# Filler matmuls on the tensor engine between the router, the slot numbering and the expert phase

A Trainium2 kernel in Tile, reviewed for correctness before it was run.

## The reference

~~~python
import math
import jax, jax.numpy as jnp
from jax import lax
import numpy as np
D_MODEL = 1024
BATCH = 1
SEQ = 512
DEPTH = 1
N_ATTN_HEADS = 8
SUB_HEAD_DIM = 64
V_HEAD_DIM = 2 * SUB_HEAD_DIM
ATTN_WIDTH = N_ATTN_HEADS * V_HEAD_DIM
ROPE_THETA = 10000.0
Q_BLOCK = 128
LAMBDA_BASE = 0.8
LAMBDA_AMP = 0.6
LAMBDA_RATE = 0.3
LRU_WIDTH = 1024
LRU_BLOCKS = 8
LRU_BLOCK_DIM = LRU_WIDTH // LRU_BLOCKS
CONV_WIDTH = 4
CONV_PAD_LEFT = (CONV_WIDTH - 1) // 2
CONV_PAD_RIGHT = CONV_WIDTH - 1 - CONV_PAD_LEFT
LRU_C = 8.0
N_DIRECTIONS = 2
N_GATED_BRANCHES = 2
PROJ_WIDTH = 3 * ATTN_WIDTH + 2 * LRU_WIDTH + N_GATED_BRANCHES * D_MODEL
SPLIT_POINTS = (ATTN_WIDTH, 2 * ATTN_WIDTH, 3 * ATTN_WIDTH,
                3 * ATTN_WIDTH + LRU_WIDTH, 3 * ATTN_WIDTH + 2 * LRU_WIDTH)
N_GROUPS = 4
EXPERTS_PER_GROUP = 4
N_EXPERTS = N_GROUPS * EXPERTS_PER_GROUP
TOP_K_IN_GROUP = 2
EXPERT_HIDDEN = 512
TOKEN_BLOCK = 128
RMS_EPS = 1e-6
kernel_name = "hybrid_diffattn_rglru_hmoe_encoder"
def rms_norm(x, gain):
    xf = x.astype(jnp.float32)
    y = xf * lax.rsqrt(jnp.mean(xf * xf, axis=-1, keepdims=True) + RMS_EPS)
    return (y * gain.astype(jnp.float32)).astype(x.dtype)
def lambda_init_fn(layer_idx):
    return LAMBDA_BASE - LAMBDA_AMP * math.exp(-LAMBDA_RATE * layer_idx)
def rope_tables(seq, dim):
    pos = jnp.arange(seq, dtype=jnp.float32)
    inv_freq = ROPE_THETA ** (-jnp.arange(0, dim, 2, dtype=jnp.float32) / dim)
    ang = pos[:, None] * inv_freq[None, :]
    return jnp.cos(ang), jnp.sin(ang)
def apply_rope(x, cos, sin):
    xf = x.astype(jnp.float32)
    x1, x2 = jnp.split(xf, 2, axis=-1)
    c = cos[None, :, None, None, :]
    s = sin[None, :, None, None, :]
    return jnp.concatenate([x1 * c - x2 * s, x1 * s + x2 * c], axis=-1).astype(x.dtype)
def diff_attention(q, k, v, lam):
    B, S, H, _, dh = q.shape
    scale = dh ** -0.5
    n_blk = S // Q_BLOCK
    qb = q.reshape(B, n_blk, Q_BLOCK, H, 2, dh).transpose(1, 0, 2, 3, 4, 5)
    def one_block(q_blk):
        s = jnp.einsum('bqhcd,bkhcd->bhcqk', q_blk, k,
                       preferred_element_type=jnp.float32) * scale
        p = jax.nn.softmax(s, axis=-1)
        p_diff = p[:, :, 0] - lam * p[:, :, 1]
        return jnp.einsum('bhqk,bkhd->bqhd', p_diff.astype(v.dtype), v)
    out = lax.map(one_block, qb)
    return out.transpose(1, 0, 2, 3, 4).reshape(B, S, H, v.shape[-1])
def centred_depthwise_conv(x, w, b):
    y = lax.conv_general_dilated(
        x, w[:, None, :], window_strides=(1,),
        padding=[(CONV_PAD_LEFT, CONV_PAD_RIGHT)],
        dimension_numbers=('NWC', 'WIO', 'NWC'),
        feature_group_count=x.shape[-1])
    return y + b
def block_diag_linear(x, w, b):
    B, S, C = x.shape
    xb = x.reshape(B, S, LRU_BLOCKS, LRU_BLOCK_DIM)
    y = jnp.einsum('bsnd,nde->bsne', xb, w)
    return y.reshape(B, S, C) + b
def rg_lru(x, w_a, b_a, w_i, b_i, lam_param, reverse):
    r = jax.nn.sigmoid(block_diag_linear(x, w_a, b_a).astype(jnp.float32))
    i = jax.nn.sigmoid(block_diag_linear(x, w_i, b_i).astype(jnp.float32))
    log_a = -LRU_C * r * jax.nn.softplus(-lam_param.astype(jnp.float32))
    a = jnp.exp(log_a)
    mult = jnp.sqrt(-jnp.expm1(2.0 * log_a))
    u = mult * (i * x.astype(jnp.float32))
    def combine(c1, c2):
        a1, b1 = c1
        a2, b2 = c2
        return a1 * a2, a2 * b1 + b2
    _, h = lax.associative_scan(combine, (a, u), axis=1, reverse=reverse)
    return h.astype(x.dtype)
def hierarchical_moe(h, w_group, b_group, w_er, b_er, w_gate, w_up, w_down):
    B, S, D = h.shape
    N = B * S
    xt = h.reshape(N, D)
    g_logits = (xt @ w_group + b_group).astype(jnp.float32)
    g_prob = jax.nn.softmax(g_logits, axis=-1)
    g_sel = jnp.argmax(g_logits, axis=-1)
    g_w = jnp.take_along_axis(g_prob, g_sel[:, None], axis=-1)
    e_logits = (xt @ w_er + b_er).astype(jnp.float32).reshape(N, N_GROUPS, EXPERTS_PER_GROUP)
    e_sel_logits = jnp.take_along_axis(e_logits, g_sel[:, None, None], axis=1)[:, 0]
    top_val, top_idx = lax.top_k(e_sel_logits, TOP_K_IN_GROUP)
    top_w = jax.nn.softmax(top_val, axis=-1) * g_w
    expert_id = g_sel[:, None] * EXPERTS_PER_GROUP + top_idx
    combine_w = jnp.sum(jax.nn.one_hot(expert_id, N_EXPERTS, dtype=jnp.float32)
                        * top_w[..., None], axis=1)
    n_blk = S // TOKEN_BLOCK
    xb = h.reshape(B, n_blk, TOKEN_BLOCK, D).transpose(1, 0, 2, 3).reshape(n_blk, B * TOKEN_BLOCK, D)
    cb = combine_w.reshape(B, n_blk, TOKEN_BLOCK, N_EXPERTS).transpose(1, 0, 2, 3)
    cb = cb.reshape(n_blk, B * TOKEN_BLOCK, N_EXPERTS).astype(h.dtype)
    def expert_block(args):
        xs, cs = args
        a = jnp.einsum('nd,edf->nef', xs, w_gate)
        u = jnp.einsum('nd,edf->nef', xs, w_up)
        hid = jax.nn.silu(a) * u * cs[:, :, None]
        return jnp.einsum('nef,efd->nd', hid, w_down)
    y = lax.map(expert_block, (xb, cb))
    y = y.reshape(n_blk, B, TOKEN_BLOCK, D).transpose(1, 0, 2, 3)
    return y.reshape(B, S, D)
def setup_inputs(seed: int = 0) -> dict:
    key = jax.random.key(seed)
    ks = jax.random.split(key, 32)
    f32 = jnp.float32
    nrm = lambda k, shape, scale: jax.random.normal(k, shape, f32) * scale
    gain = lambda k, shape: jnp.ones(shape, f32) + 0.02 * jax.random.normal(k, shape, f32)
    a_c = jax.random.uniform(ks[16], (DEPTH, N_DIRECTIONS, LRU_WIDTH), f32, 0.9, 0.999)
    a_base = a_c ** (1.0 / LRU_C)
    lru_lambda = jnp.log(a_base) - jnp.log1p(-a_base)
    return {
        "x": jax.random.normal(ks[0], (BATCH, SEQ, D_MODEL), f32),
        "norm1_gain": gain(ks[1], (DEPTH, D_MODEL)),
        "w_in": nrm(ks[2], (DEPTH, D_MODEL, PROJ_WIDTH), D_MODEL ** -0.5),
        "b_gates": nrm(ks[3], (DEPTH, N_GATED_BRANCHES * D_MODEL), 0.02),
        "q_norm_gain": gain(ks[4], (DEPTH, SUB_HEAD_DIM)),
        "k_norm_gain": gain(ks[5], (DEPTH, SUB_HEAD_DIM)),
        "lambda_q1": nrm(ks[6], (DEPTH, SUB_HEAD_DIM), 0.1),
        "lambda_k1": nrm(ks[7], (DEPTH, SUB_HEAD_DIM), 0.1),
        "lambda_q2": nrm(ks[8], (DEPTH, SUB_HEAD_DIM), 0.1),
        "lambda_k2": nrm(ks[9], (DEPTH, SUB_HEAD_DIM), 0.1),
        "attn_subln_gain": gain(ks[10], (DEPTH, V_HEAD_DIM)),
        "w_attn_o": nrm(ks[11], (DEPTH, ATTN_WIDTH, D_MODEL), ATTN_WIDTH ** -0.5),
        "conv_w": nrm(ks[12], (DEPTH, CONV_WIDTH, LRU_WIDTH), CONV_WIDTH ** -0.5),
        "conv_b": nrm(ks[13], (DEPTH, LRU_WIDTH), 0.02),
        "lru_wa": nrm(ks[14], (DEPTH, N_DIRECTIONS, LRU_BLOCKS, LRU_BLOCK_DIM, LRU_BLOCK_DIM), LRU_BLOCK_DIM ** -0.5),
        "lru_ba": nrm(ks[15], (DEPTH, N_DIRECTIONS, LRU_WIDTH), 0.02),
        "lru_wi": nrm(ks[17], (DEPTH, N_DIRECTIONS, LRU_BLOCKS, LRU_BLOCK_DIM, LRU_BLOCK_DIM), LRU_BLOCK_DIM ** -0.5),
        "lru_bi": nrm(ks[18], (DEPTH, N_DIRECTIONS, LRU_WIDTH), 0.02),
        "lru_lambda": lru_lambda,
        "w_lru_o": nrm(ks[19], (DEPTH, LRU_WIDTH, D_MODEL), LRU_WIDTH ** -0.5),
        "w_out": nrm(ks[20], (DEPTH, D_MODEL, D_MODEL), D_MODEL ** -0.5),
        "norm2_gain": gain(ks[21], (DEPTH, D_MODEL)),
        "w_group_router": nrm(ks[22], (DEPTH, D_MODEL, N_GROUPS), D_MODEL ** -0.5),
        "b_group_router": nrm(ks[23], (DEPTH, N_GROUPS), 0.01),
        "w_expert_router": nrm(ks[24], (DEPTH, D_MODEL, N_EXPERTS), D_MODEL ** -0.5),
        "b_expert_router": nrm(ks[25], (DEPTH, N_EXPERTS), 0.01),
        "w_expert_gate": nrm(ks[26], (DEPTH, N_EXPERTS, D_MODEL, EXPERT_HIDDEN), D_MODEL ** -0.5),
        "w_expert_up": nrm(ks[27], (DEPTH, N_EXPERTS, D_MODEL, EXPERT_HIDDEN), D_MODEL ** -0.5),
        "w_expert_down": nrm(ks[28], (DEPTH, N_EXPERTS, EXPERT_HIDDEN, D_MODEL), EXPERT_HIDDEN ** -0.5),
    }
def reference(x, norm1_gain, w_in, b_gates, q_norm_gain, k_norm_gain,
              lambda_q1, lambda_k1, lambda_q2, lambda_k2, attn_subln_gain, w_attn_o,
              conv_w, conv_b, lru_wa, lru_ba, lru_wi, lru_bi, lru_lambda, w_lru_o,
              w_out, norm2_gain, w_group_router, b_group_router,
              w_expert_router, b_expert_router, w_expert_gate, w_expert_up, w_expert_down):
    B, S, D = x.shape
    cos, sin = rope_tables(S, SUB_HEAD_DIM)
    for l in range(DEPTH):
        lam_init = lambda_init_fn(l)
        h = rms_norm(x, norm1_gain[l])
        proj = jnp.einsum('bsd,dc->bsc', h, w_in[l])
        q, k, v, lru_x, lru_g, gate_pre = jnp.split(proj, SPLIT_POINTS, axis=-1)
        q = q.reshape(B, S, N_ATTN_HEADS, 2, SUB_HEAD_DIM)
        k = k.reshape(B, S, N_ATTN_HEADS, 2, SUB_HEAD_DIM)
        v = v.reshape(B, S, N_ATTN_HEADS, V_HEAD_DIM)
        q = apply_rope(rms_norm(q, q_norm_gain[l]), cos, sin)
        k = apply_rope(rms_norm(k, k_norm_gain[l]), cos, sin)
        lam = (jnp.exp(jnp.sum(lambda_q1[l].astype(jnp.float32) * lambda_k1[l].astype(jnp.float32)))
               - jnp.exp(jnp.sum(lambda_q2[l].astype(jnp.float32) * lambda_k2[l].astype(jnp.float32)))
               + lam_init)
        o = diff_attention(q, k, v, lam)
        o = rms_norm(o, attn_subln_gain[l]) * (1.0 - lam_init)
        attn_d = jnp.einsum('bsc,cd->bsd', o.reshape(B, S, ATTN_WIDTH), w_attn_o[l])
        xr = centred_depthwise_conv(lru_x, conv_w[l], conv_b[l])
        h_fwd = rg_lru(xr, lru_wa[l, 0], lru_ba[l, 0], lru_wi[l, 0], lru_bi[l, 0], lru_lambda[l, 0], False)
        h_bwd = rg_lru(xr, lru_wa[l, 1], lru_ba[l, 1], lru_wi[l, 1], lru_bi[l, 1], lru_lambda[l, 1], True)
        y_lru = (h_fwd + h_bwd) * jax.nn.gelu(lru_g)
        lru_d = jnp.einsum('bsc,cd->bsd', y_lru, w_lru_o[l])
        g_attn, g_lru = jnp.split(jax.nn.sigmoid(gate_pre + b_gates[l]), N_GATED_BRANCHES, axis=-1)
        merged = g_attn * attn_d + g_lru * lru_d
        x = x + jnp.einsum('bsd,de->bse', merged, w_out[l])
        h2 = rms_norm(x, norm2_gain[l])
        x = x + hierarchical_moe(h2, w_group_router[l], b_group_router[l],
                                 w_expert_router[l], b_expert_router[l],
                                 w_expert_gate[l], w_expert_up[l], w_expert_down[l])
    return x
_drawn_inputs = setup_inputs
def setup_inputs(seed=0):
    import zlib
    import numpy as np
    out = dict(_drawn_inputs(seed))
    spreads = {}
    factors = {'b_gates': 5.03,
     'q_norm_gain': 4.467,
     'k_norm_gain': 3.01,
     'lambda_q1': 3.072,
     'lambda_k2': 8.0,
     'attn_subln_gain': 3.174,
     'lru_ba': 46.858,
     'lru_bi': 32.984,
     'b_group_router': 18.377,
     'b_expert_router': 18.553,
     'norm2_gain': 3.695}
    for name, (base, spread) in spreads.items():
        noise = np.random.default_rng([zlib.crc32(name.encode()), seed]).standard_normal(out[name].shape)
        drawn = base * np.exp(spread * noise) if base else spread * noise
        out[name] = __import__('jax').numpy.asarray(drawn.astype(out[name].dtype))
    for name, factor in factors.items():
        out[name] = (out[name] * factor).astype(out[name].dtype)
    return out
~~~

## The kernel before

This version passed the check below.

Parts that the change does not touch are left out, as marked.

~~~python
import math
from contextlib import ExitStack
import numpy as np
import concourse.bass as bass
import concourse.tile as tile
from concourse import bass_utils, mybir
from concourse._compat import with_exitstack
F32 = mybir.dt.float32
F32R = mybir.dt.float32r
BF16 = mybir.dt.bfloat16
U32 = mybir.dt.uint32
I32 = mybir.dt.int32
AF = mybir.ActivationFunctionType
ALU = mybir.AluOpType
AX = mybir.AxisListType
P = 128
D = 1024
S = 512
KD = D // P
NT = S // P
NH = 8
EPS = 1e-6
LAM_INIT = 0.8 - 0.6 * math.exp(-0.3 * 0)
N_EXP = 16
HID = 512
CAP = 104
NR = -(-S // CAP)
RAW = 3
GATES = ((4, 7), (), (4, 7), (1, 3, 5, 7))
RAW1 = 8
HOLD = 4
SOON = 2
EARLY = 1
P0 = 2
BEHIND = 29
FIRST = 3
HEAD = 18000
VALUES = 2500
LGATES = 13500
TURN = 1500
LOGITS = 1500
ROWS = S + P
PP = {}
_o = 0
for _n, _w in (("g1", 8), ("convw", 32), ("convb", 8), ("ba", 16), ("bi", 16), ("lam", 16),
               ("bg", 16), ("sub", 1), ("g2c", 8)):
    PP[_n] = (_o, _o + _w)
    _o += _w
NPP = _o
RW = {}
_o = 0
for _n, _w in (("qg", 64), ("kg", 64), ("lq1", 64), ("lk1", 64), ("lq2", 64), ("lk2", 64), ("g2", 1024), ("rb", 20)):
    RW[_n] = (_o, _o + _w)
    _o += _w
NRW = _o
CS = {}
_o = 0
for _n, _w in (("ident", P), ("tok", NT * 4), ("slot", 1), ("nslot", 1), ("beat", 32),
               ("cos", NT * 32), ("sin", NT * 32), ("tri", P), ("iota", P)):
    CS[_n] = (_o, _o + _w)
    _o += _w
NCS = _o
NCS0, NCS1 = CS["cos"][0], CS["tri"][0]
def _constants():
    c = np.zeros((P, NCS), np.float32)
    p = np.arange(P)
    def put(n, v):
        c[:, CS[n][0]:CS[n][1]] = np.asarray(v, np.float32).reshape(P, -1)
    put("ident", np.eye(P))
    put("tri", p[:, None] < p[None, :])
    put("iota", np.broadcast_to(p[None, :] + 1, (P, P)))
# ... lines 72 to 92 left out
def hybrid_layer(ctx, tc, x, w_in, w_ao, w_lo, w_out, w_lg, w_rt, w_eg, w_eu, w_ed, pp, rw, cst, out):
    nc = tc.nc
    PE, ACT, DVE, POOL = nc.tensor, nc.scalar, nc.vector, nc.gpsimd
    mm = PE.matmul
    def f(ap):
        return ap.bitcast(F32)
    const = ctx.enter_context(tc.tile_pool(name="const", bufs=1))
    par = ctx.enter_context(tc.tile_pool(name="par", bufs=1))
    keep = ctx.enter_context(tc.tile_pool(name="keep", bufs=1))
    wraw = ctx.enter_context(tc.tile_pool(name="wraw", bufs=RAW))
    wspl = ctx.enter_context(tc.tile_pool(name="wspl", bufs=4))
    psp = ctx.enter_context(tc.tile_pool(name="psp", bufs=1, space=bass.MemoryType.PSUM))
    dram = ctx.enter_context(tc.tile_pool(name="dscr", bufs=1, space=bass.MemoryType.DRAM))
    def pj(name):
        return psp.tile([P, 512], F32, tag="J", name=name, bufs=2)
    def pss(name):
        return psp.tile([P, 512], F32, tag="S", name=name, bufs=3)
    def pm(name, dt=F32):
        return psp.tile([P, 512], dt, tag="M", name=name, bufs=3)
    C = const.tile([P, NCS0], F32, name="cst_sb")
    nc.gpsimd.dma_start(C, cst[:, 0:NCS0])
    PPt = const.tile([P, NPP], F32, name="pp_sb")
    nc.gpsimd.dma_start(PPt, pp)
    NRW1 = RW["g2"][0]
    n1 = tc.alloc_tile_pool(name="n1", bufs=1, side="right")
    R1 = n1.tile([P, NRW1], F32, name="rw_sb")
    nc.gpsimd.dma_start(R1, rw[0:1, 0:NRW1].broadcast_to([P, NRW1]))
    T1 = n1.tile([P, NCS1 - NCS0], F32, name="cst_tab")
# ... lines 121 to 128 left out
    def unit(tag, shape, dt, name):
        pool, n = places[tag]
        return pool.tile(shape, dt, tag=tag, name=name, bufs=n)
    ident = cs("ident")
    mhalf = const.tile([P, 32], F32, name="mhalf")
    POOL.memset(mhalf, -0.5)
# ... lines 135 to 140 left out
    def load_split(src, name, behind=()):
        hs, ls_ = [], []
        for i in range(2):
            t = wraw.tile([P, 1024], F32, tag="raw", name=f"{name}_r{i}")
            nc.sync.dma_start(t, src[:, i * 1024:(i + 1) * 1024])
            hi = wspl.tile([P, 1024], F32R, tag="whi", name=f"{name}_h{i}")
            lo = wspl.tile([P, 1024], F32R, tag="wlo", name=f"{name}_l{i}")
            with ExitStack() as order:
                for ins in behind[i:i + 1]:
                    order.enter_context(tc.issue_after(ins))
                split(hi, lo, t)
            hs += [hi[:, q * 256:(q + 1) * 256] for q in range(4)]
            ls_ += [lo[:, q * 256:(q + 1) * 256] for q in range(4)]
        return hs, ls_
    def mm3(ps, wh, wl, ah, al, first=True, last=True):
        mm(ps, wh, ah, start=first, stop=False)
        mm(ps, wh, al, start=False, stop=False)
        return mm(ps, wl, ah, start=False, stop=last)
    hmp = ctx.enter_context(tc.tile_pool(name="hm", bufs=1))
    hT = [hmp.tile([P, KD, S], F32R, tag=f"hm{i}", name=f"hT{i}") for i in range(2)]
    xs = n1.tile([P, NT, D], F32, name="xs")
    for t in range(NT):
        nc.sync.dma_start(xs[:, t], x[t * P:(t + 1) * P])
    st1 = n1.tile([P, 3, NT], F32, name="st1")
    sqj = n1.tile([P, D], F32, name="sqj")
    for t in range(NT):
# ... lines 167 to 169 left out
        if t < NT - 2:
            DVE.tensor_scalar(xs[:, t], xs[:, t], st1[:, 2, t:t + 1], None, op0=ALU.mult)
    with tc.issue_after(lms.ins):
        for t in range(NT - 2, NT):
            for c in range(2 if t == NT - 1 else 1):
# ... lines 175 to 177 left out
    for k in range(KD):
        ps = pm(f"hps{k}")
        for t in range(NT):
            PE.transpose(ps[:, t * P:(t + 1) * P], xs[:, t, k * P:(k + 1) * P], ident)
        la = ACT.activation(hT[0][:, k], ps, AF.Copy, scale=g1[:, k:k + 1])
        if k == 2:
# ... lines 184 to 186 left out
    for i_ in (la, ld, lpw):
        par_order.enter_context(tc.issue_after(i_.ins))
    hb = par.tile([P, 64], F32, name="hb")
    DVE.tensor_scalar(hb[:, 0:16], prm("ba"), 0.5, None, op0=ALU.mult)
    DVE.tensor_scalar(hb[:, 16:32], prm("bi"), 0.5, None, op0=ALU.mult)
    DVE.tensor_scalar(hb[:, 32:48], prm("bg"), 0.5, None, op0=ALU.mult)
    sp = n1.tile([P, 8, 16], F32, name="sp")
# ... lines 194 to 210 left out
    sp2 = par.tile([P, 2, 16], F32, name="sp2")
# ... lines 212 to 214 left out
    lt = n1.tile([P, 2, 64], F32, name="lt")
    ls = par.tile([P, 4], F32, name="ls")
# ... lines 217 to 222 left out
    NEGLAM = ls[:, 3:4]
    rope = unit("rope", [P, 4, NT, 64], F32, "rope")
    kg8 = n1.tile([P, 64], F32, name="kg8")
    POOL.tensor_scalar(kg8, row("kg"), 8.0, None, op0=ALU.mult)
# ... lines 227 to 237 left out
    subg = par.tile([P, 1], F32, name="subg")
# ... lines 239 to 244 left out
    def go_on(last, n):
# ... lines 246 to 248 left out
        for h in due:
            held.remove(h)
            with tc.issue_after(last.ins):
                h[1]()
    def proj_T(ps, w, cb, act):
# ... lines 254 to 257 left out
    def proj_N(ps, w, t, act):
        for k in range(KD):
            a, b = act[0][:, k, t * P:(t + 1) * P], act[1][:, k, t * P:(t + 1) * P]
            mm(ps, a, w[0][k], start=(k == 0), stop=False)
            mm(ps, a, w[1][k], start=False, stop=False)
            last = mm(ps, b, w[0][k], start=False, stop=(k == KD - 1))
            go_on(last, 3 * 256)
    gat = tc.alloc_tile_pool(name="gat", bufs=1)
    gT = gat.tile([P, KD, S], F32, name="gT")
    h2d = dram.tile([ROWS, D], F32, name="h2d")
    zt = gT[:, KD - 2:KD].rearrange("p k s -> p (k s)")
    with tc.issue_after(lpw.ins):
        POOL.memset(zt, 0.0)
        nc.gpsimd.dma_start(h2d[S:ROWS], zt)
        nc.gpsimd.dma_start(out[S:ROWS], zt)
    yp = tc.alloc_tile_pool(name="yl", bufs=1)
    yG = [yp.tile([P, 2, S], F32, tag=f"y{j}", name=f"yG{j}") for j in range(4)]
    yT = [[None] * 4, [None] * 4]
    lp = tc.alloc_tile_pool(name="lru", bufs=1, side="right", reuse_waits="tile")
    xpt = [lp.tile([P, S + 3], F32, name=f"xp{i}") for i in range(2)]
# ... lines 278 to 291 left out
    def gate_chunk(i, dst):
        for p_ in gate_pieces(i, dst):
            p_()
    def y_chunk(j, behind=()):
        wy = load_split(w_in[16 + j], f"wy{j}", behind)
        for cb in range(2):
# ... lines 298 to 300 left out
    def lru_front(j):
        wx = load_split(w_in[12 + j], f"wx{j}")
        wgr = wraw.tile([P, 1024], F32, tag="raw", name=f"wgr{j}")
        nc.sync.dma_start(wgr, w_lg[j])
        wgh = wspl.tile([P, 1024], F32R, tag="whi", name=f"wgh{j}")
        wgl = wspl.tile([P, 1024], F32R, tag="wlo", name=f"wgl{j}")
        split(wgh, wgl, wgr)
        ua = []
        tz = lp.tile([P, 4, S], F32, tag="tz", name=f"tz{j}", bufs=2)
        tu = lp.tile([P, 4, S], F32, tag="tu", name=f"tu{j}", bufs=2)
        for cb in range(2):
# ... lines 312 to 316 left out
            xr = lp.tile([P, S], F32, tag="xr", name=f"xr{c}", bufs=2)
# ... lines 318 to 320 left out
            xrh = lp.tile([P, S], F32R, tag="xrh", name=f"xrh{c}")
            xrl = lp.tile([P, S], F32R, tag="xrl", name=f"xrl{c}")
            split(xrh, xrl, xr)
            def lru_gates(cb=cb, c=c, xr=xr, xrh=xrh, xrl=xrl):
                for d in range(2):
# ... lines 326 to 332 left out
                    av = lp.tile([P, S], F32, tag=f"av{cb}{d}", name=f"av{c}_{d}", bufs=2)
# ... lines 334 to 341 left out
    def lru_back(j, ua, tz, tu):
# ... lines 343 to 356 left out
        for i in range(2):
            if i and j < 3:
                yT[i][j] = unit(f"u{j}", [P, 2, S], F32R, f"yT{i}{j}")
            else:
                yT[i][j] = yp.tile([P, 2, S], F32R, tag=f"yl{j}" if i else f"y{j}", name=f"yT{i}{j}")
# ... lines 362 to 381 left out
    late = ctx.enter_context(tc.tile_pool(name="late", bufs=1, side="right", reuse_waits="tile"))
# ... lines 383 to 386 left out
    rbr = late.tile([P, 20], F32, name="rbr")
    wrt = late.tile([P, KD, 20], F32, name="wrt")
    at = tc.alloc_tile_pool(name="att", bufs=1, side="right", reuse_waits="tile")
    class Pair:
        pass
    def qk_half(pr, qi, tp):
        j = pr.j
        if tp == 0:
            pr.w = load_split(w_in[4 * qi + j], f"wqk{qi}{j}")
            pr.qr[qi] = unit("qr", [P, NT, 256], F32, f"qr{qi}{j}")
            pr.ss = at.tile([P, NT, 4], F32, tag="ss", name=f"ss{qi}{j}", bufs=2)
        qr, ss = pr.qr[qi], pr.ss
        ps = pj(f"qps{qi}{j}{tp}")
        for t2 in range(2):
            proj_N(ps[:, t2 * 256:(t2 + 1) * 256], pr.w, 2 * tp + t2, hT)
        tsl = slice(2 * tp, 2 * tp + 2)
        sq = at.tile([P, S], F32, tag="tmp", bufs=2, name=f"sq{qi}{j}{tp}")
# ... lines 404 to 409 left out
        t2t = at.tile([P, 2, 4, 64], F32, tag="tmp", bufs=2, name=f"t2{qi}{j}{tp}")
        rs_ = at.tile([P, 8], F32, tag="rk", bufs=2, name=f"rk{qi}{j}{tp}")
# ... lines 412 to 421 left out
    def v_half(pr, tp):
        j = pr.j
        if tp == 0:
            pr.w = load_split(w_in[8 + j], f"wv{j}")
            pr.vhl = {}
        vhl = unit("vb" if tp else "va", [P, 2, 2, 256], F32R, f"vhl{j}{tp}")
        ps = pj(f"vps{j}{tp}")
        for t2 in range(2):
            proj_N(ps[:, t2 * 256:(t2 + 1) * 256], pr.w, 2 * tp + t2, hT)
# ... lines 431 to 434 left out
    def stack(pr, hh, qi):
        j = pr.j
        ps = pm(f"tps{qi}{j}{hh}")
        for t in range(NT):
            PE.transpose(ps[:, t * P:(t + 1) * P], pr.qr[qi][:, t, hh * P:(hh + 1) * P], ident)
        names = ("q",) if qi == 0 else ("k0", "k1")
        st = [unit(n, [P, 2, S], F32R, f"st_{n}{j}{hh}") for n in names]
        for s in range(2):
            own, oth = slice(64 * s, 64 * s + 64), slice(64 - 64 * s, 128 - 64 * s)
# ... lines 444 to 456 left out
    def scores(pr, hh, t):
        h = 2 * pr.j + hh
        if t == 0:
            pr.s0s[hh] = at.tile([P, NT], F32, tag="s0s", name=f"s0s{h}", bufs=2)
            pr.on[hh] = at.tile([P, NT, P], F32, tag="on", name=f"on{h}", bufs=2)
        mx = at.tile([P, 6], F32, tag="mx", name=f"mx{h}{t}", bufs=3)
        ee = unit("ee", [P, 2, S], F32, f"ee{h}{t}")
        for c in range(2):
            ps = pss(f"sps{h}{t}{c}")
            q = pr.st[hh, 0, c, 0][:, t * P:(t + 1) * P]
            mm(ps, q, pr.st[hh, 1, c, 0], start=True, stop=False)
            l = mm(ps, q, pr.st[hh, 1, c, 1], start=False, stop=True)
            go_on(l, 2 * 512)
            DVE.tensor_reduce(mx[:, c:c + 1], ps, axis=AX.X, op=ALU.max, negate=True)
            ACT.activation(ee[:, c], ps, AF.Exp, bias=mx[:, c:c + 1],
                           accum_out=(pr.s0s[hh][:, t:t + 1] if c == 0 else mx[:, 3:4]))
        return mx, ee
    def apply_v(pr, hh, t, mx, ee):
# ... lines 475 to 477 left out
        DVE.scalar_tensor_tensor(ee[:, 0], ee[:, 1], mx[:, 5:6], ee[:, 0], op0=ALU.mult, op1=ALU.add)
        pt = pm(f"pps{h}{t}")
        for kb in range(NT):
            PE.transpose(pt[:, kb * P:(kb + 1) * P], ee[:, 0, kb * P:(kb + 1) * P], ident)
        PT = unit("PT", [P, 2, S], F32R, f"PT{h}_{t}")
        split(PT[:, 0], PT[:, 1], pt)
        def outputs():
            po = pm(f"ops{h}{t}")
            for i in range(2):
                for kb in range(NT):
                    mm(po[:, 0:256], PT[:, i, kb * P:(kb + 1) * P], pr.vhl[kb // 2][:, kb % 2, hh],
                       start=(kb == 0 and i == 0), stop=(kb == NT - 1 and i == 1))
            ACT.copy(pr.on[hh][:, t], po[:, P:256])
            DVE.tensor_tensor(pr.on[hh][:, t], pr.on[hh][:, t], po[:, 0:P], op=ALU.add)
            if t == NT - 1:
                finish_head(pr, hh)
        held.append([VALUES, outputs])
    def finish_head(pr, hh):
        h = 2 * pr.j + hh
        on, s0s = pr.on[hh], pr.s0s[hh]
        so = at.tile([P, 3, NT], F32, tag="so", name=f"so{h}", bufs=2)
        sj = at.tile([P, P], BF16, tag="sj", name=f"sj{h}")
# ... lines 500 to 505 left out
        def turn():
            pt = pm(f"otp{h}")
            for t in range(NT):
                PE.transpose(pt[:, t * P:(t + 1) * P], on[:, t], ident)
            if pr.j < 3:
                ACT.activation(oT[pr.j][:, hh], pt, AF.Copy, scale=subg)
            else:
                hi, lo = new_o(h)
                ACT.activation(hi, pt, AF.Copy, scale=subg)
                DVE.scalar_tensor_tensor(lo, pt, subg, f(hi), op0=ALU.mult, op1=ALU.subtract)
        held.append([HEAD, turn])
    oS = {}
    def new_o(h):
        o = unit(("qr", "qr", "va", "vb", "q", "k0", "k1", "ee")[h], [P, 2, S], F32R, f"o{h}")
        oS[h] = o[:, 0], o[:, 1]
        return oS[h]
# ... lines 522 to 526 left out
    def lru_out(i):
        w = load_split(w_lo[i], f"wlo{i}")
        for cb in range(2):
            j = 2 * i + cb
            ps = pj(f"lps{j}")
            proj_T(ps, w, cb, lambda i_, k: yT[i_][k // 2][:, k % 2])
            DVE.scalar_tensor_tensor(gT[:, j], gT[:, j], 1.0, ps, op0=ALU.add, op1=ALU.mult)
# ... lines 534 to 552 left out
    yp.release()
    oT = [unit(f"u{j}", [P, 2, S], F32, f"oT{j}") for j in range(3)]
    gap = tc.alloc_tile_pool(name="ga", bufs=1, reuse_waits="tile")
    gA = gap.tile([P, KD, S], F32, name="gA")
    gates = [p_ for i in range(4) for p_ in gate_pieces(i, gA)]
    for j in range(4):
# ... lines 559 to 562 left out
        if nxt:
            for n, p_ in zip((0, 1, 2, 3, 5, 6), pieces(nxt)):
                beside[n].append(p_)
            beside[5].append(lambda: stack(nxt, 0, 0))
            beside[6].append(lambda: stack(nxt, 0, 1))
            for n in GATES[j]:
                beside[n].append(gates.pop(0))
        else:
            for n, h in ((2, 0), (2, 1), (3, 2), (4, 3), (5, 4), (6, 5)):
                beside[n].append(lambda h=h: split_o(h))
            for n in GATES[j]:
                beside[n].append(gates.pop(0))
        steps = [(hh, t) for hh in range(2) for t in range(NT)]
        sm = {0: scores(pr, *steps[0])}
# ... lines 577 to 585 left out
    mT = [hmp.tile([P, KD, S], F32R, tag=f"hm{i}", name=f"mT{i}") for i in range(2)]
    for i in range(4):
        w = load_split(w_ao[i], f"wao{i}")
        for cb in range(2):
            j = 2 * i + cb
            ps = pj(f"aps{j}")
            proj_T(ps, w, cb, lambda i_, k: oS[k][i_])
            DVE.scalar_tensor_tensor(gA[:, j], gA[:, j], 1.0, ps, op0=ALU.add, op1=ALU.mult)
# ... lines 594 to 598 left out
    gat.release()
    mraw1 = ctx.enter_context(tc.tile_pool(name="mraw1", bufs=1, side="right", reuse_waits="tile"))
    places["mr"] = mraw1, RAW1 - 3
    places["h2"] = mraw1, 2
    places["sq"] = mraw1, 1
    places["y2"] = mraw1, 1
    x2 = [unit(tag, [P, D], F32, f"x2_{tag}") for tag in ("u0", "u1", "u2", "rope")]
    h2 = {}
    x2Ts = unit("sq", [P, 2, 512], F32, "x2Ts")
    npost = [0]
    for t in range(NT):
        nc.gpsimd.dma_start(x2[t], x[t * P:(t + 1) * P])
    ms = ctx.enter_context(tc.tile_pool(name="ms", bufs=1, side="right", reuse_waits="tile"))
    rp = tc.alloc_tile_pool(name="router", bufs=1, side="right", reuse_waits="tile")
    st2 = rp.tile([P, 5, NT], F32, name="st2")
    rs = st2[:, 4]
    lg = rp.tile([P, NT, 5, 4], F32, name="lg")
    lg1 = rp.tile([P, NT, 20], F32, name="lg1")
    goh = rp.tile([P, NT, 4], F32, name="goh")
    cnt = rp.tile([P, NT, 5, 4], F32, name="cnt")
    o1 = rp.tile([P, NT, 16], F32, name="o1")
    sqj2 = unit("y2", [P, 512], BF16, "sqj2")
    sel = ms.tile([P, NT, 16], BF16, name="sel")
    rank = ms.tile([P, NT, 16], F32, name="rank")
    rt = ms.tile([P, 2, P], F32, name="rt")
    nc.gpsimd.dma_start(rt, cst[:, NCS1:NCS].rearrange("p (c i) -> p c i", c=2))
    tri = rp.tile([P, P], BF16, name="tri")
    DVE.tensor_copy(tri, rt[:, 0])
    ones = rp.tile([P, P], BF16, name="ones")
    DVE.memset(ones, 1.0)
    V = ms.tile([P, NT, 16, 10], BF16, name="V")
    DVE.tensor_copy(V[:, :, :, 0:4], _bc(cs("tok").rearrange("p (t c) -> p t c", t=NT), 2, 16))
    iota, slot, nslot = rt[:, 1], cs("slot"), cs("nslot")
    def post(t, part, c0, c1, then, eng=None):
        n = c1 - c0
        sq_ = ACT.activation(sqj2[:, 0:n], x2[t][:, c0:c1], AF.Square, accum_out=st2[:, part, t:t + 1])
        pt = pm(f"x2ps{t}{part}")
        for k in range(n // P):
            PE.transpose(pt[:, k * P:(k + 1) * P], x2[t][:, c0 + k * P:c0 + (k + 1) * P], ident)
        x2T = x2Ts[:, npost[0] % 2, 0:n]
        npost[0] += 1
        c_ = ACT.copy(x2T, pt[:, 0:n])
        def logits():
            pl = pss(f"lps2{t}{part}")
            for k in range(n // P):
                mm(pl[:, 0:20], x2T[:, k * P:(k + 1) * P], wrt[:, c0 // P + k], start=(k == 0), stop=(k == n // P - 1))
            return then(pl[:, 0:20])
        held.append([LOGITS, logits])
        return c_.ins
    def residual(t, ps, c0, c1):
        xsl = x2[t][:, c0:c1]
        DVE.tensor_tensor(xsl, xsl, ps, op=ALU.add)
    def scaled(eng, t, c0, c1):
        i = t // 2, c0 // 512
        if c0 % 512 == 0 and t % 2 == 0:
            h2[i] = unit("h2", [P, 2, 512], F32, f"h2_{t}{c0}")
        half = h2[i][:, t % 2]
        i_ = eng.tensor_tensor(half[:, c0 % 512:(c1 - 1) % 512 + 1], x2[t][:, c0:c1], g2r[:, c0:c1], op=ALU.mult)
        if c1 % 512 == 0:
            nc.sync.dma_start(h2d[t * P:(t + 1) * P, c1 - 512:c1], half)
        return i_.ins
    def post_a(t):
        scaled(POOL, t, 0, 512)
        post(t, 0, 0, 512, lambda pl: DVE.tensor_copy(lg1[:, t], pl))
    def post_b(t):
        scaled(POOL, t, 512, 768)
        post(t, 1, 512, 768, lambda pl: DVE.tensor_tensor(lg1[:, t], lg1[:, t], pl, op=ALU.add))
        DVE.scalar_tensor_tensor(st2[:, 3, t:t + 1], st2[:, 0, t:t + 1], D * EPS, st2[:, 1, t:t + 1],
                                 op0=ALU.add, op1=ALU.add)
    for i in range(3):
        w = load_split(w_out[i], f"wo{i}")
        for tp in range(2):
            ps = pj(f"wops{i}{tp}")
            for t2 in range(2):
                proj_N(ps[:, t2 * 256:(t2 + 1) * 256], w, 2 * tp + t2, mT)
            for t in (2 * tp, 2 * tp + 1):
                residual(t, ps[:, (t % 2) * 256:(t % 2 + 1) * 256], i * 256, (i + 1) * 256)
                if i:
                    held.append([TURN, lambda t=t, i=i: (None, post_a, post_b)[i](t)])
    beat = _bc(cs("beat").rearrange("p (i j) -> p i j", i=4), 1, 5)
    pr = pss("rank")
    def route(t):
        l_ = lg[:, t]
        bt = rp.tile([P, 5, 4, 8], F32, tag="bt", name=f"bt{t}")
        DVE.tensor_tensor(bt[:, :, :, 0:4], _bc(l_, 2, 4), _bc(l_, 3, 4), op=ALU.is_ge)
        DVE.tensor_tensor(bt[:, :, :, 4:8], _bc(l_, 2, 4), _bc(l_, 3, 4), op=ALU.is_gt)
        DVE.tensor_tensor(bt, bt, beat, op=ALU.mult)
        DVE.tensor_reduce(cnt[:, t], bt, axis=AX.X, op=ALU.add)
        DVE.tensor_scalar(goh[:, t], cnt[:, t, 0], 0.5, None, op0=ALU.is_lt)
        sel_ = DVE.scalar_tensor_tensor(sel[:, t].rearrange("p (g e) -> p g e", g=4), cnt[:, t, 1:5], 1.5, _bc(goh[:, t], 2, 4),
                                 op0=ALU.is_lt, op1=ALU.mult)
        DVE.scalar_tensor_tensor(o1[:, t].rearrange("p (g e) -> p g e", g=4), cnt[:, t, 1:5], 0.5, _bc(goh[:, t], 2, 4),
                                 op0=ALU.is_lt, op1=ALU.mult)
        block = pr[:, 16 * t:16 * (t + 1)]
        mm(block, tri, sel[:, t], start=(t == 0), stop=True)
        rank_(t)
        block = pr[:, 16 * (t + 1):16 * (t + 2)]
        for u in range(t + 1):
            mm(block, ones, sel[:, u], start=(u == 0), stop=(t == NT - 1 and u == t))
        return sel_.ins
    def rank_(t):
        DVE.scalar_tensor_tensor(rank[:, t], pr[:, 16 * t:16 * (t + 1)], 1.0, sel[:, t], op0=ALU.add, op1=ALU.mult)
    class Slots:
        def __init__(self, e, r, pool, n):
            self.e, self.r, self.pool, self.n = e, r, pool, n
            self.M = pool.tile([P, NT, CAP], BF16, tag="M", name=f"M{e}_{r}", bufs=3)
            self.ps = pm(f"slt{e}_{r}")
            self.sums = pool.tile([CAP, 4], F32, tag="svt", name=f"svt{e}_{r}", bufs=6)
            self.ix = pool.tile([CAP, 1], U32, tag="ix", name=f"ix{e}_{r}", bufs=6)
            self.wt, self.rs = self.sums[:, 1:2], self.sums[:, 2:3]
        def some(self, t0, t1):
            e, r, M, n = self.e, self.r, self.M, self.n
            rr = rank[:, t0:t1, e]
            if r:
                rr = self.pool.tile([P, NT], F32, tag="rr", name=f"rr{e}_{r}")
                DVE.tensor_scalar(rr, rank[:, :, e], float(-r * CAP), None, op0=ALU.add)
            DVE.tensor_tensor(M[:, t0:t1], _bc(iota[:, 0:CAP], 1, t1 - t0), _bc(rr, 2, CAP), op=ALU.is_equal)
            for t in range(t0, t1):
                mm(self.ps[0:CAP, 0:n], M[:, t], V[:, t, e, 0:n], start=(t == 0), stop=(t == NT - 1))
        def sum_(self, i0, i1):
            ps = self.ps[0:CAP, 1 + 3 * i0:1 + 3 * i1].rearrange("p (a b) -> p a b", b=3)
            DVE.tensor_reduce(self.sums[:, i0:i1], ps, axis=AX.X, op=ALU.add)
        def ids(self):
            sums = self.sums
            self.sum_(0, self.n // 3)
            DVE.tensor_scalar(sums[:, 3:4], self.ps[0:CAP, 0:1], nslot[0:CAP], slot[0:CAP], op0=ALU.mult, op1=ALU.add)
            return DVE.tensor_tensor(self.ix, sums[:, 3:4], sums[:, 0:1], op=ALU.add)
        def weights(self):
            self.ps = pm(f"slw{self.e}")
            for t in range(NT):
                mm(self.ps[0:CAP, 4:10], self.M[:, t], V[:, t, self.e, 4:10], start=(t == 0), stop=(t == NT - 1))
            self.sum_(1, 3)
    def post_c(t):
        rs_ = st2[:, 4, t:t + 1]
        def then(pl):
            DVE.scalar_tensor_tensor(lg[:, t].rearrange("p g e -> p (g e)"), pl, rs_, lg1[:, t], op0=ALU.mult, op1=ALU.add)
            return route(t)
        c_ = post(t, 2, 768, D, then)
        DVE.tensor_tensor(st2[:, 3, t:t + 1], st2[:, 3, t:t + 1], st2[:, 2, t:t + 1], op=ALU.add)
        rpow(rs_, st2[:, 3, t:t + 1])
        DVE.scalar_tensor_tensor(lg1[:, t], lg1[:, t], rs_, rbr, op0=ALU.mult, op1=ALU.add)
        return c_
    w = load_split(w_out[3], "wo3")
    for t in range(NT):
        ps = pj(f"wopt{t}")
        proj_N(ps[:, 0:256], w, t, mT)
        residual(t, ps[:, 0:256], 768, D)
        if t < NT - 1:
            held.append([TURN, lambda t=t: (post_c(t), scaled(POOL, t, 768, D), nc.gpsimd.dma_start(out[t * P:(t + 1) * P], x2[t]))])
    while held:
        held.pop(0)[1]()
    sq3 = post_c(NT - 1)
    h2_3 = scaled(POOL, NT - 1, 768, D)
    last_logits = held.pop(0)[1]
    sel3 = last_logits()
    first = Slots(0, 0, ms, 4)
    with tc.issue_after(sel3):
        first.some(0, NT - 1)
    def gather(ix, dst):
        return nc.gpsimd.indirect_dma_start(out=dst, out_offset=None, in_=h2d,
                                     in_offset=bass.IndirectOffsetOnAxis(ap=ix, axis=0))
    def scatter_add(ix, src):
        nc.gpsimd.indirect_dma_start(out=out, out_offset=bass.IndirectOffsetOnAxis(ap=ix, axis=0),
                                     in_=src, in_offset=None, compute_op=ALU.add)
    hx = hmp.tile([P, KD, S], F32R, tag="hm0", name="hx").rearrange("p k s -> p (k s)")
    hy = f(hmp.tile([P, KD, S], F32R, tag="hm1", name="hy").rearrange("p k s -> p (k s)"))
    def place(buf, n, e):
        i = 2 * n + e % 2
        return buf[:, i * D:(i + 1) * D]
    ids = {}
    y2 = unit("y2", [P, D], F32, "y2")
    def numbers(e):
        if e:
            sl = Slots(e, 0, ms, 4 if e < FIRST else 10)
            sl.some(0, NT)
        else:
# ... lines 775 to 778 left out
    def fetch(e):
        sl = ids[e][0]
        ids[e] = sl, place(hy, 0, e)[0:CAP]
        return gather(*(sl.ix, ids[e][1]))
    def tokens(e):
        return numbers(e), fetch(e)
    ix0, g0 = tokens(0)
    with tc.issue_after(ix0.ins):
        ix1, g1 = tokens(1)
    with tc.issue_after(ix1.ins):
        ix2 = numbers(2)
    w_order = ExitStack()
    for i_ in (ix2, g1):
        w_order.enter_context(tc.issue_after(i_.ins))
    gl, el = lg[:, :, 0], lg[:, :, 1:5].rearrange("p t g e -> p t (g e)")
    gm = rp.tile([P, NT], F32, name="gm")
    DVE.tensor_reduce(gm, gl, axis=AX.X, op=ALU.max)
    ge_ = rp.tile([P, NT, 4], F32, name="gexp")
    DVE.tensor_tensor(ge_, gl, _bc(gm, 2, 4), op=ALU.subtract)
    ACT.activation(ge_, ge_, AF.Exp)
    gw = rp.tile([P, NT], F32, name="gw")
    DVE.tensor_reduce(gw, ge_, axis=AX.X, op=ALU.add)
    DVE.reciprocal(gw, gw)
    o2 = rp.tile([P, NT, 16], F32, name="o2")
    DVE.tensor_tensor(o2, sel, o1, op=ALU.subtract)
    m12 = rp.tile([P, 2, NT], F32, name="m12")
    comb = rp.tile([P, NT, 16], F32, name="comb")
# ... lines 806 to 808 left out
    w2 = rp.tile([P, 3, NT], F32, name="w2")
# ... lines 810 to 818 left out
    DVE.tensor_tensor(comb, o1, o2, op=ALU.add)
    for part in range(3):
        DVE.tensor_copy(V[:, :, :, 7 + part], _bc(rs, 2, 16))
        if part < 2:
            DVE.tensor_tensor(rs, rs, V[:, :, 0, 7 + part], op=ALU.subtract)
    for part in range(3):
        lv = DVE.tensor_copy(V[:, :, :, 4 + part], comb)
        if part < 2:
            DVE.tensor_tensor(comb, comb, V[:, :, :, 4 + part], op=ALU.subtract)
    cmax = rp.tile([P, 1], F32, name="cmax")
    DVE.tensor_reduce(cmax, pr[:, 16 * NT:16 * (NT + 1)], axis=AX.X, op=ALU.max)
    cmi = ms.tile([P, 1], I32, name="cmi")
    DVE.tensor_copy(cmi, cmax)
    nc.gpsimd.dma_start(out[S - P:S], x2[NT - 1])
    w_order.close()
    rp.release()
    mo = ctx.enter_context(tc.tile_pool(name="moe", bufs=1, side="right", reuse_waits="tile"))
# ... lines 836 to 838 left out
    def load(src, name):
        t = unit(raws[nload[0] % len(raws)], [P, 1024], F32, name)
        nload[0] += 1
        if BEHIND < nload[0] <= len(raws):
            with tc.issue_after(g1.ins):
                nc.gpsimd.dma_start(t, src)
        else:
            nc.sync.dma_start(t, src)
        return t
    def load_split_e(src, name):
        t = load(src, name)
        with ExitStack() as order:
            if SOON < nload[0] <= HOLD:
                order.enter_context(tc.issue_after(sq3))
                order.enter_context(tc.issue_after((lv if nload[0] > SOON + EARLY else ix1).ins))
                order.enter_context(tc.issue_after(h2_3))
            return split_e(t, name, DVE)
    def split_e(t, name, eng=DVE):
        hi = wspl.tile([P, 1024], F32R, tag="whi", name=name + "_h")
        lo = wspl.tile([P, 1024], F32R, tag="wlo", name=name + "_l")
        split(hi, lo, t, eng)
        return hi, lo
    identc = ident[0:CAP, 0:CAP]
    def part(buf, n, e):
        return place(buf, n, e)[:, 0:KD * CAP].rearrange("p (k c) -> p k c", k=KD)
    def turn(name, src, k0, dst):
        ps = pm(name)
        for k in range(4):
            tr_ = PE.transpose(ps[:, k * CAP:(k + 1) * CAP], src[:, (k0 + k) * P:(k0 + k + 1) * P], identc)
        v = ps[:, 0:4 * CAP].rearrange("p (k c) -> p k c", k=4)
        if len(dst) == 2:
            split(*dst, v)
        else:
            ACT.copy(dst[0], v)
        return tr_.ins
    def prep(e):
        xs_ = [part(hx, i, e) for i in range(2)]
        return xs_, [lambda k0=k0: turn(f"xgp{e}{k0}", ids[e][1], k0, [q[:, k0:k0 + 4] for q in xs_]) for k0 in (0, 4)]
    def gate_up(e, gi, wsrc, x_, between):
        pg = pj(f"mgu{e}{gi}")
        for c in range(4):
            wh, wl = load_split_e(wsrc[e, c], f"we{e}{gi}{c}")
            for kk in range(2):
                k = 2 * c + kk
                mm3_(pg[0:CAP], x_[0][:, k], x_[1][:, k], wh[:, kk * HID:(kk + 1) * HID], wl[:, kk * HID:(kk + 1) * HID],
                     k == 0, k == KD - 1)
            for p_ in between.get(c, ()):
                p_()
        return pg[0:CAP]
    def mm3_(ps, ah, al, wh, wl, first, last):
        mm(ps, ah, wh, start=first, stop=False)
        mm(ps, ah, wl, start=False, stop=False)
        last_mm[0] = mm(ps, al, wh, start=False, stop=last).ins
    last_mm = [None]
    def behind(p_):
        with tc.issue_after(last_mm[0]):
            return p_()
    si_ins = []
    def hidden(i, sl, pg, pu):
        i %= 2
        si = place(hy, 1, 1)[0:CAP, i * HID:(i + 1) * HID]
        ACT.activation(si, pg, AF.Silu, scale=sl.rs)
        si_ins.append(DVE.scalar_tensor_tensor(si, si, sl.wt, pu, op0=ALU.mult, op1=ALU.mult).ins)
        return si
    def down(e, ht, between):
        py = [pss(f"py{e}{n}")[0:CAP] for n in range(2)]
        raw = [load(w_ed[e, k], f"wd{e}{k}") for k in range(4)]
        order = ExitStack()
        for k in range(4):
            if e == N_EXP - 1 and k == 1:
                order.enter_context(tc.issue_after(si_ins[-1]))
            wh, wl = split_e(raw[k], f"wd{e}{k}")
            for n in range(2):
                sl = slice(n * 512, (n + 1) * 512)
                mm3_(py[n], ht[0][:, k], ht[1][:, k], wh[:, sl], wl[:, sl], k == 0, k == 3)
            for p_ in between.get(k, ()):
                p_()
        add_out(ids[e][0].ix, py, (y2 if e % 2 else place(hy, 1, 0))[0:CAP])
        order.close()
    def add_out(ix, py, y):
# ... lines 919 to 921 left out
    def hid_t(name, dt=F32R):
        return mo.tile([P, 4, CAP], dt, tag=name[0:2], name=name)
    xe, todo = prep(0)
    with tc.issue_after([p_() for p_ in todo][-1]):
        fetch(2)
    hid = {}
    for e in range(N_EXP + 1):
        if e < N_EXP:
            if e < FIRST:
                ids[e][0].weights()
        early = {}
# ... lines 933 to 948 left out
        if e < N_EXP:
            pu = gate_up(e, 1, w_eu, xe, {0: {P0: todo}, 1: {n: [lambda p_=p_: behind(p_)] for n, p_ in enumerate(todo)}}.get(e, {}))
            si = hidden(e, ids[e][0], pg, pu)
        xe = xn
    hf2 = hmp.tile([P, KD, S], F32, tag="hm0", name="hf2").rearrange("p k s -> p (k s)")
    rv = nc.values_load(cmi[0:1, 0:1], min_val=0, max_val=S)
    with tc.If(rv > CAP):
        for e in range(N_EXP):
            for r in range(1, NR):
                sl = Slots(e, r, ms, 10)
                sl.some(0, NT)
                sl.ids()
                xg = place(hy, 0, r)[0:CAP]
                gather(sl.ix, xg)
                xf = part(hf2, 0, r)
                for k0 in (0, 4):
                    turn(f"fxp{e}_{r}{k0}", xg, k0, [xf[:, k0:k0 + 4]])
                pgu = []
                for gi, wsrc in ((0, w_eg), (1, w_eu)):
                    pg = pj(f"fgu{e}{r}{gi}")[0:CAP]
                    for c in range(4):
                        w = load(wsrc[e, c], f"fw{e}{r}{gi}{c}").rearrange("p (a b) -> p a b", a=2)
                        for kk in range(2):
                            k = 2 * c + kk
                            mm(pg, xf[:, k], w[:, kk], start=(k == 0), stop=(k == KD - 1))
                    pgu.append(pg)
                si = hidden(r, sl, *pgu)
                hf = hid_t(f"hhf{e}_{r}", F32)
                turn(f"fpt{e}{r}", si, 0, [hf])
                py = [pss(f"fpy{e}_{r}{n}")[0:CAP] for n in range(2)]
                for k in range(4):
                    w = load(w_ed[e, k], f"fwd{e}{r}{k}")
# ... lines 981 to 983 left out
def kernel(**inputs):
# ... lines 985 to 1033 left out
    for name, a in arr.items():
        a = np.ascontiguousarray(a)
        arrays[f"in_{name}_dram"] = a
        args.append(nc.dram_tensor(f"in_{name}_dram", a.shape, mybir.dt.from_np(a.dtype), kind="ExternalInput").ap())
    out = nc.dram_tensor("out_0_dram", (ROWS, D), F32, kind="ExternalOutput").ap()
# ... lines 1039 to 1043 left out
~~~

## The change

The tensor engine clock falls back after a few microseconds without work. The stretch from the last router logits through the slot numbering of the first three experts leaves it mostly idle while VectorE works. The change issues small runs of throw-away bf16 matmuls there, counted by `IDLE`, each placed behind a chosen real tensor-engine instruction with `tc.issue_after`. The matmuls multiply `ones` by a constant half of the old square-scratch tile and write a PSUM bank that is free at that time, so the expert matmuls should start with a warm array.

~~~diff
--- before.py
+++ after.py
@@ -34,8 +34,9 @@
 P0 = 2
 BEHIND = 29
 FIRST = 3
 HEAD = 18000
+IDLE = (2, 6, 5, 5, 14)
 VALUES = 2500
 LGATES = 13500
 TURN = 1500
 LOGITS = 1500
@@ -616,9 +617,11 @@
     lg1 = rp.tile([P, NT, 20], F32, name="lg1")
     goh = rp.tile([P, NT, 4], F32, name="goh")
     cnt = rp.tile([P, NT, 5, 4], F32, name="cnt")
     o1 = rp.tile([P, NT, 16], F32, name="o1")
-    sqj2 = unit("y2", [P, 512], BF16, "sqj2")
+    two = unit("y2", [P, 2, 512], BF16, "sqj2")
+    sqj2, idle = two[:, 0], two[:, 1]
+    DVE.memset(idle, 1.0)
     sel = ms.tile([P, NT, 16], BF16, name="sel")
     rank = ms.tile([P, NT, 16], F32, name="rank")
     rt = ms.tile([P, 2, P], F32, name="rt")
     nc.gpsimd.dma_start(rt, cst[:, NCS1:NCS].rearrange("p (c i) -> p c i", c=2))
@@ -633,9 +636,11 @@
         n = c1 - c0
         sq_ = ACT.activation(sqj2[:, 0:n], x2[t][:, c0:c1], AF.Square, accum_out=st2[:, part, t:t + 1])
         pt = pm(f"x2ps{t}{part}")
         for k in range(n // P):
-            PE.transpose(pt[:, k * P:(k + 1) * P], x2[t][:, c0 + k * P:c0 + (k + 1) * P], ident)
+            tr_ = PE.transpose(pt[:, k * P:(k + 1) * P], x2[t][:, c0 + k * P:c0 + (k + 1) * P], ident)
+        if (t, part) == (NT - 1, 2):
+            stay_busy(0, tr_.ins)
         x2T = x2Ts[:, npost[0] % 2, 0:n]
         npost[0] += 1
         c_ = ACT.copy(x2T, pt[:, 0:n])
         def logits():
@@ -674,8 +679,13 @@
             for t in (2 * tp, 2 * tp + 1):
                 residual(t, ps[:, (t % 2) * 256:(t % 2 + 1) * 256], i * 256, (i + 1) * 256)
                 if i:
                     held.append([TURN, lambda t=t, i=i: (None, post_a, post_b)[i](t)])
+    idle_to, counted = [], []
+    def stay_busy(i, behind):
+        with tc.issue_after(behind):
+            for _ in range(IDLE[i]):
+                mm(idle_to[0], ones, idle, start=True, stop=True)
     beat = _bc(cs("beat").rearrange("p (i j) -> p i j", i=4), 1, 5)
     pr = pss("rank")
     def route(t):
         l_ = lg[:, t]
@@ -693,9 +703,11 @@
         mm(block, tri, sel[:, t], start=(t == 0), stop=True)
         rank_(t)
         block = pr[:, 16 * (t + 1):16 * (t + 2)]
         for u in range(t + 1):
-            mm(block, ones, sel[:, u], start=(u == 0), stop=(t == NT - 1 and u == t))
+            l_ = mm(block, ones, sel[:, u], start=(u == 0), stop=(t == NT - 1 and u == t))
+        if t == NT - 2:
+            counted.append(l_.ins)
         return sel_.ins
     def rank_(t):
         DVE.scalar_tensor_tensor(rank[:, t], pr[:, 16 * t:16 * (t + 1)], 1.0, sel[:, t], op0=ALU.add, op1=ALU.mult)
     class Slots:
@@ -713,9 +725,11 @@
                 rr = self.pool.tile([P, NT], F32, tag="rr", name=f"rr{e}_{r}")
                 DVE.tensor_scalar(rr, rank[:, :, e], float(-r * CAP), None, op0=ALU.add)
             DVE.tensor_tensor(M[:, t0:t1], _bc(iota[:, 0:CAP], 1, t1 - t0), _bc(rr, 2, CAP), op=ALU.is_equal)
             for t in range(t0, t1):
-                mm(self.ps[0:CAP, 0:n], M[:, t], V[:, t, e, 0:n], start=(t == 0), stop=(t == NT - 1))
+                l_ = mm(self.ps[0:CAP, 0:n], M[:, t], V[:, t, e, 0:n], start=(t == 0), stop=(t == NT - 1))
+            if r == 0 and e < FIRST and t1 == NT:
+                stay_busy(2 + e, l_.ins)
         def sum_(self, i0, i1):
             ps = self.ps[0:CAP, 1 + 3 * i0:1 + 3 * i1].rearrange("p (a b) -> p a b", b=3)
             DVE.tensor_reduce(self.sums[:, i0:i1], ps, axis=AX.X, op=ALU.add)
         def ids(self):
@@ -746,8 +760,10 @@
         if t < NT - 1:
             held.append([TURN, lambda t=t: (post_c(t), scaled(POOL, t, 768, D), nc.gpsimd.dma_start(out[t * P:(t + 1) * P], x2[t]))])
     while held:
         held.pop(0)[1]()
+    idle_to.append(pj("idle_ps2"))
+    stay_busy(1, counted[0])
     sq3 = post_c(NT - 1)
     h2_3 = scaled(POOL, NT - 1, 768, D)
     last_logits = held.pop(0)[1]
     sel3 = last_logits()
~~~

## The check

The check is the build for the chip, then a run in the instruction-level simulator with its race detector on. The run must end, and the outputs must be finite and agree with the reference within bounds. The ways it can end:

A. it passes
B. a data race: two accesses to the same memory (SBUF, PSUM or DRAM) that nothing orders, a PSUM bank conflict among them
C. a semaphore race: a wait that different increments can meet, or an increment or clear that is not ordered with a wait and can change what the wait sees
D. deadlock or hang: instructions wait on each other for ever, whether the build finds the cycle, the simulator stops, or the run times out
E. NaN or inf turns up in an output or on the way
F. wrong values: finite, but they differ from the reference by more than the check allows
G. a read of memory that was never written or still holds another tile's data, or an access out of bounds
H. the build refuses the kernel: no space, an operand or instruction that the hardware rules do not allow, or a check of the builder such as low-precision accumulation
I. the chip stops the program with an error

## The review, before the run

**PSUM bank of the filler.** `idle_to.append(pj("idle_ps2"))` takes one of the two "J" slots. Tags J, S and M hold 2 + 3 + 3 = 8 banks, so no bank is added.
- The J tiles are first written in the order `wopt0..3`, `idle_ps2`, `mgu00`, `mgu01`.
- `idle_ps2` needs `wopt2` or `wopt3` released. That means a DVE `residual` read, which depends on nothing later.
- `mgu00` takes the other slot. `mgu01` must wait until the last filler, `stay_busy(4, ...)`, is done.
- That filler follows the matmuls of `numbers(2)`, which need `rank`, `V` and `M`. The three `M` buffers cover experts 0 to 2. Nothing there needs `mgu00`, `mgu01` or a gather, so there is no slot cycle.

**Accumulation bits.** Each filler matmul is `start=True, stop=True` over the whole 2 KiB bank that it alone owns. `start` clears bits only in that bank, so the open groups in `pr` and in `slt0_0` keep theirs. The bank is never read. The next owner, also written by PE, opens with `k == 0` as `start`. Write after write stays within one engine, in issue order.

**The shared scratch tile, the place of least trust.** `two = unit("y2", [P, 2, 512], BF16, "sqj2")` is 2048 bytes in a slot sized by the later `y2`, 4096 bytes, so no space is added.
- `y2 = unit("y2", [P, D], F32, "y2")` is now called before `numbers(0..2)` issue fillers that read `idle`.
- A slot passes over at the new tile's first write, which is in `down(1)`. The release of `two` depends on all its accessors.
- The kernel already relies on this. `pr = pss("rank")` stays in use across more later `pss` tiles than its tag has slots.
- The first write to `y2` therefore waits for the PE reads of `idle`.

**Initialisation and overlap.** `DVE.memset(idle, 1.0)` writes all 512 columns that are read. `sqj2` is the other half, so the ACT squares never touch those bytes. The memset is now the tile's first write, and `mraw1` has `reuse_waits="tile"`, so older owners of the region are waited for. `ones` is set before any filler, and every filler that reads it precedes `rp.release()` in the code. The `mo` pool waits by tile.

**Counts and indices.**
- `stay_busy(1)` and `stay_busy(0)` run once each.
- `first.some(0, NT - 1)` has `t1 = 3` and adds none.
- Completing expert 0's tiles reaches `t1 == NT` and gives index 2. Experts 1 and 2 give 3 and 4.
- Experts from 3 on, and the overflow path with `r >= 1`, are excluded.
- `IDLE` has five entries, and 2+6+5+5+14 = 32 matmuls are added, far from a run-time limit.

**Python order.**
- `counted` is filled in `route(2)`. `post_c(2)` and its logits have run by the end of `while held: held.pop(0)[1]()`, before `counted[0]` is read.
- `idle_to` is appended before `post_c(NT - 1)` calls `stay_busy(0, tr_.ins)`.
- The reuse of `l_` in `route` comes after its last use as `lg[:, t]`.
- `post` still returns `c_.ins`, and `route` still returns `sel_.ins`.

**Ordering edges.** All `behind` arguments are PE instructions, and `issue_after` adds edges only for PE instructions traced in the block. Each points to an earlier instruction, so the edges by themselves close no cycle. The surrounding `tc.issue_after(ix1.ins)` concerns DVE.

**Operand rules.** The stationary operand is bf16 [128,128], the moving one bf16 [128,512], and the output is 512 fp32 in one bank. This is the limit in the Trainium skill's "PSUM — Partial Sum Buffer". The same `ones` already feeds the rank counts.

**Numerics.** The filler value is 128 everywhere and goes nowhere. No operand of a real computation changes.

**Races.** DVE to PE on `idle`, PE to the `y2` writer, and the DVE read of a `wopt` bank to the PE filler are all tile dependencies or releases that Tile guards with semaphores. No manual semaphore is touched.

Chances: A 0.91, B 0.02, C 0.005, D 0.025, E 0.005, F 0.01, G 0.015, H 0.01, I 0.00.

Forecast: A.

## The result

The version passed the check.

## An earlier try

An earlier version of this change deadlocked:

~~~text
DeadlockException: Deadlock detected!
Tile we210_6606 (needed by I-6607, InstDMACopy from kernel.py::861) is waiting for a slot of tag 'rope' of pool 'keep' (bufs=1); all of that tag's slots are held by x2_rope_5274.
Tile wd12_6527 (needed by I-6528, InstDMACopy from kernel.py::861) is waiting for a slot of tag 'u1' of pool 'keep' (bufs=1); all of that tag's slots are held by x2_u1_5272.
Tile wd11_6525 (needed by I-6526, InstDMACopy from kernel.py::861) is waiting for a slot of tag 'u0' of pool 'keep' (bufs=1); all of that tag's slots are held by x2_u0_5271.
Tile wd13_6529 (needed by I-6530, InstDMACopy from kernel.py::861) is waiting for a slot of tag 'u2' of pool 'keep' (bufs=1); all of that tag's slots are held by x2_u2_5273.
Tile we302_6690 (needed by I-6691, InstDMACopy from kernel.py::861) is waiting for a slot of tag 'PT' of pool 'late' (bufs=2); all of that tag's slots are held by we002_6154, we003_6166.
Tile sqj2_5292 (needed by I-5492, InstActivation from kernel.py::636) is waiting for a slot of tag 'y2' of pool 'mraw1' (bufs=1); all of that tag's slots are held by sqj2_5293.
[cut]
~~~

From that version to this one:

~~~diff
--- before.py
+++ after.py
@@ -612,19 +612,20 @@
     ms = ctx.enter_context(tc.tile_pool(name="ms", bufs=1, side="right", reuse_waits="tile"))
     rp = tc.alloc_tile_pool(name="router", bufs=1, side="right", reuse_waits="tile")
     st2 = rp.tile([P, 5, NT], F32, name="st2")
     rs = st2[:, 4]
     lg = rp.tile([P, NT, 5, 4], F32, name="lg")
     lg1 = rp.tile([P, NT, 20], F32, name="lg1")
     goh = rp.tile([P, NT, 4], F32, name="goh")
     cnt = rp.tile([P, NT, 5, 4], F32, name="cnt")
     o1 = rp.tile([P, NT, 16], F32, name="o1")
-    sqj2, idle = (unit("y2", [P, 2, 512], BF16, "sqj2")[:, i] for i in range(2))
+    two = unit("y2", [P, 2, 512], BF16, "sqj2")
+    sqj2, idle = two[:, 0], two[:, 1]
     DVE.memset(idle, 1.0)
     sel = ms.tile([P, NT, 16], BF16, name="sel")
     rank = ms.tile([P, NT, 16], F32, name="rank")
     rt = ms.tile([P, 2, P], F32, name="rt")
     nc.gpsimd.dma_start(rt, cst[:, NCS1:NCS].rearrange("p (c i) -> p c i", c=2))
     tri = rp.tile([P, P], BF16, name="tri")
     DVE.tensor_copy(tri, rt[:, 0])
     ones = rp.tile([P, P], BF16, name="ones")
     DVE.memset(ones, 1.0)
~~~

## Which parts matter

Each of these was run through the same check:

- the change without its part at lines 697 to 697 (from `mm(block, ones, sel[:, u], start=(u == 0), stop=(t == NT - 1 and u == `) of the kernel before: was refused by the build ("IndexError: list index out of range /   line 1054, in kernel: hybrid_layer(tc, *args, out) /   line 763, in hybrid_layer: stay_busy(1, counted[0])")
- the change without its part at lines 717 to 750 (from `mm(self.ps[0:CAP, 0:n], M[:, t], V[:, t, e, 0:n], start=(t == 0), stop`) of the kernel before: was refused by the build ("IndexError: list index out of range /   line 762, in hybrid_layer: sq3 = post_c(NT - 1) /   line 748, in post_c: c_ = post(t, 2, 768, D, then)")

## Why

**The scratch tile and its slot.** This is the one place where a run shows the change in a deadlock. The earlier try differs by a single statement: `(unit("y2", [P, 2, 512], BF16, "sqj2")[:, i] for i in range(2))`. That expression calls `unit` once per half, so it makes two tiles of tag `y2`, which has one slot (`places["y2"] = mraw1, 1`).

A tile takes its slot at its first write. In code order the first write is `DVE.memset(idle, 1.0)`, so the second tile, `sqj2_5293`, is the holder. The later write is the Square in `post`, the InstActivation at kernel.py::636. It needs the first tile, `sqj2_5292`, which is the waiter.

The holder is released only after its last reader, and its readers are the fillers. The fillers of `stay_busy(1, counted[0])` stand behind the count matmuls of `route(2)`. Those need `sel`, which comes from `lg`, which is scaled by `rs_`. `rs_` comes from `rpow` over `st2`, and the Squares fill `st2` through `accum_out`. So the Square waits for fillers that wait for the Square. Four of the weight tiles in the message wait for slots that the x2 tiles hold, and a fifth, `we302_6690`, waits for slots that two earlier weight tiles hold. In code order they come after `post`; they read as followers of the same stop.

With `two = unit(...)` there is one tile, and `two[:, 0]` and `two[:, 1]` are views of it. The memset takes the slot and the Squares write the same tile. The next owner is `y2`. The code as printed passes `y2` on only for odd experts in `down`, after every filler in code order, so its wait on the PE reads of `idle` points backwards.

**PSUM.** `idle_to.append(pj("idle_ps2"))` gives the fillers a bank of their own among the two of tag J. The tiles before it, `wopt2` and `wopt3`, are freed by the DVE reads in `residual`. The expert tiles `mgu…` come later, and no filler needs them.

The separate bank also protects numbers. In code order `stay_busy(1, ...)` falls between the count matmuls that write block 3 of `pr` and the `tri` matmul that adds to block 3 with `start=False`. On the chip, a filler with `start=True` in spare columns of `pr` would clear that bank's bits, and the `tri` matmul would then overwrite instead of add (not run). This rests on the Trainium skill, "PSUM — Partial Sum Buffer".

**Python order.** Two runs decide this.
- Without the part that appends to `counted`, the build stops at `stay_busy(1, counted[0])`. The append must happen in a `route` call that runs before that read; `route(2)`, which has run by the end of the `while held` loop, is the last of these. Testing `t == NT - 1` instead would leave the list empty there, since `route(3)` runs only at `last_logits()` (not run).
- Without the part that includes `idle_to.append(...)`, the build stops inside `post_c(NT - 1)`, in `post`. There `stay_busy(0, tr_.ins)` reads `idle_to[0]`.

**Index guard.** `if r == 0 and e < FIRST and t1 == NT` keeps `2 + e` within the five entries of `IDLE` and keeps the fillers out of the overflow path. Removing it was not run.

**Not settled.** Both partial runs failed on an empty list, so they say nothing about scheduling or timing. No run drops the memset, moves the fillers to another bank or removes `issue_after`. No timing is shown, so whether the fillers gain anything is open.

## On a chip

The purpose of the change, keeping the array clock up, is not tested by a correctness pass. The Trainium skill's "TensorE: Matmul & The Clock Gate" describes a free-running window of about 3.4 µs, so whether 2, 6, 5, 5 and 14 fillers span the gaps needs a profile on a chip. Nothing shown measures it.

## The review in hindsight

The forecast was right. The deciding step was to name the shared scratch tile as the place of least trust and to follow its slot to the next owner: "A slot passes over at the new tile's first write, which is in `down(1)`. The release of `two` depends on all its accessors." The earlier try broke on exactly this tag, by the same rule of slot and release.

The step is slightly incomplete. The review checked the later `y2`, but did not say that both halves must come from one `unit` call, which is what separates this version from the deadlock. The code shown to it had one call, so the conclusion was unaffected.

The Python-order section also held. Both partial runs failed on the very lists, `counted` and `idle_to`, whose filling order it had traced.

## What to carry to other kernels

When one scratch tile is split for two uses, check that the allocation call runs once and that both uses are views of its result; a comprehension around the call makes a second tile, and with one slot the two can wait on each other for ever. When a tile gains late readers, follow the chain from its first write to its last reader and ask whether any of those readers depends on another tile of the same tag. Give throw-away matmuls a PSUM bank of their own, because a `start` clears the accumulation bits over the whole bank in the quadrants it writes.
